# A change to a kernel

A Trainium2 kernel in Tile. Each change is traced through the code before it is run; then its result is given, and at the end why.

## The inputs

From the reference program:

~~~python
D_MODEL = 2048
BATCH = 1
SEQ = 256
DEPTH = 2
CHUNK = 64
Q_BLOCK = 128
N_MIXERS = 2
CONV_WIDTH = 31
N_HEADS = 16
QK_NOPE_DIM = 128
QK_ROPE_DIM = 64
V_HEAD_DIM = 128
Q_LORA_RANK = 512
KV_LORA_RANK = 512
D_FF = 4 * D_MODEL
ROPE_THETA = 10000.0
NORM_EPS = 1e-6
LN_EPS = 1e-5
N_CONV_LAYERS = (DEPTH + 1) // 2
N_MLA_LAYERS = DEPTH // 2
kernel_name = "hybrid_conformer_conv_mla_sqrelu_trunk"
_drawn_inputs = setup_inputs
def setup_inputs(seed: int = 0) -> dict:
    key = jax.random.key(seed)
    ks = iter(jax.random.split(key, 32))
    f32 = jnp.float32
    def dense(shape, fan_in):
        return jax.random.normal(next(ks), shape, f32) * (fan_in ** -0.5)
    def gain(shape):
        return 1.0 + 0.02 * jax.random.normal(next(ks), shape, f32)
    def bias(shape):
        return 0.02 * jax.random.normal(next(ks), shape, f32)
    Nc, Nm, D = N_CONV_LAYERS, N_MLA_LAYERS, D_MODEL
    x = jax.random.normal(next(ks), (BATCH, SEQ, D), f32)
    positions = jnp.broadcast_to(jnp.arange(SEQ, dtype=jnp.int32)[None, :], (BATCH, SEQ))
    return {
        "x": x,
        "positions": positions,
        "norm_mixer_g": gain((DEPTH, D)),
        "norm_mlp_g": gain((DEPTH, D)),
        "conv_w_pw1": dense((Nc, D, 2 * D), D),
        "conv_b_pw1": bias((Nc, 2 * D)),
        "conv_w_dw": dense((Nc, CONV_WIDTH, D), CONV_WIDTH),
        "conv_b_dw": bias((Nc, D)),
        "conv_ln_g": gain((Nc, D)),
        "conv_ln_b": bias((Nc, D)),
        "conv_w_pw2": dense((Nc, D, D), D),
        "conv_b_pw2": bias((Nc, D)),
        "mla_w_in": dense((Nm, D, Q_LORA_RANK + KV_LORA_RANK + QK_ROPE_DIM), D),
        "mla_q_norm_g": gain((Nm, Q_LORA_RANK)),
        "mla_kv_norm_g": gain((Nm, KV_LORA_RANK)),
        "mla_w_q_up": dense((Nm, Q_LORA_RANK, N_HEADS * (QK_NOPE_DIM + QK_ROPE_DIM)), Q_LORA_RANK),
        "mla_w_kv_up": dense((Nm, KV_LORA_RANK, N_HEADS * (QK_NOPE_DIM + V_HEAD_DIM)), KV_LORA_RANK),
        "mla_w_o": dense((Nm, N_HEADS * V_HEAD_DIM, D), N_HEADS * V_HEAD_DIM),
        "mlp_w1": dense((DEPTH, D, D_FF), D),
        "mlp_w2": dense((DEPTH, D_FF, D), D_FF),
        "final_norm_g": gain((D,)),
    }
def setup_inputs(seed=0):
    import zlib
    import numpy as np
    out = dict(_drawn_inputs(seed))
    spreads = {}
    factors = {'norm_mixer_g': 4.019,
     'conv_b_pw1': 4.105,
     'conv_ln_g': 3.94,
     'conv_ln_b': 4.626,
     'conv_b_pw2': 2.671,
     'mla_q_norm_g': 8.0,
     'mla_kv_norm_g': 8.0,
     'final_norm_g': 2.905}
    for name, (base, spread) in spreads.items():
        noise = np.random.default_rng([zlib.crc32(name.encode()), seed]).standard_normal(out[name].shape)
        drawn = base * np.exp(spread * noise) if base else spread * noise
        out[name] = __import__('jax').numpy.asarray(drawn.astype(out[name].dtype))
    for name, factor in factors.items():
        out[name] = (out[name] * factor).astype(out[name].dtype)
    return out
~~~

## The kernel

This version passes the check below. Parts that the changes do not touch are left out, as marked.

~~~python
import math
from contextlib import ExitStack
from fractions import Fraction
import concourse.bass as bass
import concourse.tile as tile
from concourse import mybir
from concourse._compat import with_exitstack
from concourse.masks import make_identity
F32 = mybir.dt.float32
F32R = mybir.dt.float32r
BF16 = mybir.dt.bfloat16
I32 = mybir.dt.int32
AF = mybir.ActivationFunctionType
ALU = mybir.AluOpType
AX = mybir.AxisListType
P = 128
D = 2048
KC = D // P
T = 2
S = T * P
FF = 4 * D
NB = 512
NNB = D // NB
W = 31
PAD = W - 1
H = 16
DN = 128
DR = 64
DV = 128
QR = 512
KR = 512
CHUNK = 64
PARTS = 4
PAD_CONST = 24
PAD_SMALL = 32
PAD_RIGHT = 48
PAD_KV = 8
PAD_O = 56
WB = 6
LOOK = WB // 2 - 1
LAST_PE = 22
SIDE = 2
# ... lines 43 to 57 stand in the diff
LN_EPS = 1e-5
SCALE = (DN + DR) ** -0.5
NEG = -1.0e30
TWO_PI = 2.0 * math.pi
def two_pi_parts(n, bits=6):
    rest = Fraction("6.283185307179586476925286766559005768394338798750")
    parts, lsb = [], Fraction(1, 8)
    for _ in range(n):
        q = (rest // lsb) * lsb
        parts.append(float(q))
        rest -= q
        lsb /= 1 << bits
    return parts
PI_PARTS = two_pi_parts(9)
@with_exitstack
def trunk_kernel(
    ctx: ExitStack,
    tc: tile.TileContext,
    x: bass.AP,
    positions: bass.AP,
    norm_mixer_g: bass.AP,
    norm_mlp_g: bass.AP,
    conv_w_pw1: bass.AP,
    conv_b_pw1: bass.AP,
    conv_w_dw: bass.AP,
    conv_b_dw: bass.AP,
    conv_ln_g: bass.AP,
    conv_ln_b: bass.AP,
    conv_w_pw2: bass.AP,
    conv_b_pw2: bass.AP,
    mla_w_in: bass.AP,
    mla_q_norm_g: bass.AP,
    mla_kv_norm_g: bass.AP,
    mla_w_q_up: bass.AP,
    mla_w_kv_up: bass.AP,
    mla_w_o: bass.AP,
    mlp_w1: bass.AP,
    mlp_w2: bass.AP,
    final_norm_g: bass.AP,
    inv_freq: bass.AP,
    out: bass.AP,
):
    nc = tc.nc
    PSUM = bass.MemoryType.PSUM
    const = ctx.enter_context(tc.tile_pool(name="const", bufs=1))
    main = ctx.enter_context(tc.tile_pool(name="main", bufs=1))
    wpool = ctx.enter_context(tc.tile_pool(name="wpool", bufs=2))
    small = ctx.enter_context(tc.tile_pool(name="small", bufs=2))
    psum, psum_cx = {}, [ExitStack()]
    def repool(name, **banks):
        psum_cx[0].close()
        psum_cx[0] = ExitStack()
        psum.clear()
        for kind, n in banks.items():
            psum[kind] = psum_cx[0].enter_context(tc.tile_pool(name=kind + name, bufs=n, space=PSUM, reuse_waits="tile"))
    ctx.callback(lambda: psum_cx[0].close())
    const.tile([P, PAD_CONST], F32, name="pad_const")
    small.tile([P, PAD_SMALL], F32, tag="pad_small", name="pad_small", bufs=1)
    edge = ctx.enter_context(tc.tile_pool(name="edge", bufs=1, side="right"))
# ... lines 117 to 119 left out
    def nm(s):
        uid[0] += 1
        return f"{s}_{uid[0]}"
    def acc_tile():
        return psum["acc"].tile([P, NB], F32, tag="acc", name=nm("acc"))
    def tr_tile():
        return psum["tr"].tile([P, NB], F32, tag="tr", name=nm("tr")) if "tr" in psum else acc_tile()
    def load(srcs, nj, pool=None):
        shape = [P, nj, sum(src.shape[-1] for src in srcs)]
        if pool is None:
            raw = wpool.tile(shape, F32, tag="raw", name=nm("raw"), bufs=3)
        else:
            raw = pool.tile(shape, F32, tag="more", name=nm("raw"), bufs=1)
        at = 0
# ... lines 134 to 137 left out
    def split_half(raw, h, eng):
        _, nj, cols = raw.shape
        js = slice(h * nj // 2, (h + 1) * nj // 2)
        hi = wpool.tile([P, nj // 2, cols], F32R, tag="hi", name=nm("hi"), bufs=WB)
        lo = wpool.tile([P, nj // 2, cols], F32R, tag="lo", name=nm("lo"), bufs=WB)
        nc.scalar.activation(hi, raw[:, js, :], AF.Copy)
        eng.tensor_tensor(lo, raw[:, js, :], hi.bitcast(F32), op=ALU.subtract)
# ... lines 145 to 147 left out
        parts = [split_half(raw, h, eng) for h in range(2)]
# ... lines 149 to 162 left out
    def hi_part(ps, hi, scale=1.0):
        nc.scalar.activation(hi, ps, AF.Copy, scale=scale)
    def lo_part(ps, hi, lo, scale=None):
        if scale is None:
            nc.vector.tensor_tensor(lo, ps, hi.bitcast(F32), op=ALU.subtract)
        else:
            nc.vector.scalar_tensor_tensor(
                out=lo, in0=ps, scalar=scale, in1=hi.bitcast(F32), op0=ALU.mult, op1=ALU.subtract
# ... lines 171 to 223 left out
    def stage_rows(pool, srcs, queue):
        stage = pool.tile([P, P], F32, tag="stage", name=nm("stage"), bufs=6)
        at = 0
# ... lines 227 to 235 left out
    n_vecs, n_vecs2 = (sum(r for _, r in v) for v in (vec_rows, vec_rows2))
# ... lines 237 to 243 left out
    def right_pool(name, bufs):
        xt_cx[0].close()
        xt_cx[0] = ExitStack()
        return xt_cx[0].enter_context(tc.tile_pool(name=name, bufs=bufs, side="right", reuse_waits="tile"))
    ctx.callback(lambda: xt_cx[0].close())
    def open_xt(name):
        pool = right_pool(name, 1)
        xt[:] = [
            pool.tile([P, KC // NNB, 2 * S], F32R, name=nm("xt")) for _ in range(NNB)
# ... lines 253 to 257 left out
    scratch = main.tile([P, NB], F32, name="scratch")
    xh_kt = lambda k, t: xh(k)[:, t * P : (t + 1) * P]
    xl_kt = lambda k, t: xl(k)[:, t * P : (t + 1) * P]
    def residual_stage(last, gain, r_scale=None):
        ssq = small.tile([P, T, NNB], F32, tag="ssq", name=nm("ssq")) if last else None
        def add(n, ps, t):
            sl = slice(n * NB, (n + 1) * NB)
# ... lines 265 to 267 left out
                nc.vector.scalar_tensor_tensor(
                    out=xs[:, t, sl], in0=ps[t], scalar=r_scale[:, t : t + 1], in1=xs[:, t, sl],
                    op0=ALU.mult, op1=ALU.add,
                )
        def prepare(n, only=None):
            sl = slice(n * NB, (n + 1) * NB)
            if last:
                if gain is not None:
                    for j in range(2):
                        to_T(xs, 4 * n + 2 * j, xh, xl, gain)
                for t in range(T) if only is None else [only]:
                    nc.scalar.activation(scratch, xs[:, t, sl], AF.Square, accum_out=ssq[:, t, n : n + 1])
        return ssq, add, prepare
    def product_A(w, k_lo, nk, hi, lo, add, prepare, blocks=range(NNB), due=(), finish=None, before=None):
        due = list(due)
        for n in blocks:
            ps = [acc_tile() for _ in range(T)]
            n_end = 3 if finish is not None and n == blocks[-1] else 0
            wjs = []
            def products(u, t):
                for j in range(4):
                    k = 4 * u + j
                    mm3(ps[t], hi(k, t), lo(k, t), *wjs[u](j), k == 0, k == nk - 1)
            for u in range(nk // 4):
                wjs.append(load_split([rows(w, k_lo + 4 * u, 4, n * NB, NB)], 4))
                if u < nk // 4 - n_end:
                    for j in range(4):
                        k = 4 * u + j
                        for t in range(T):
                            mm3(ps[t], hi(k, t), lo(k, t), *wjs[u](j), k == 0, k == nk - 1)
                while due:
                    prepare(due.pop(0))
                if u == 0 and n_end:
                    before()
            if n_end:
                for t in range(T):
                    for u in range(nk // 4 - n_end, nk // 4):
                        products(u, t)
                    add(n, ps, t)
                    prepare(n, t)
                    finish(t)
            else:
                for t in range(T):
                    add(n, ps, t)
                due.append(n)
        while due:
            prepare(due.pop(0))
    NPAIR = FF // P // PARTS // 2
    A11, A22, A12, S3, S1, S2, S4 = range(7)
    class Unit:
        def __init__(self, src, nj, chunks):
# ... lines 319 to 331 stand in the diff
            if len(raws) < len(units):
                unit = units[len(raws)]
# ... lines 334 to 339 stand in the diff
                return
            done[0] += 1
            unit, c = chunks[n]
            held = late[:]
            late.clear()
            more = unit.chunks[c].prep(raws[unit], parts.setdefault(unit, {}))
            if more is not None:
                late.append(more)
            for fn in held:
                fn()
            if c == unit.last_read:
                start(homes[unit])
        for home in (None, None, None, pool):
# ... lines 353 to 361 stand in the diff
                    late.pop(0)()
                for fn in todo[: 2 if n < len(chunks) - 1 else None]:
                    todo.remove(fn)
                    fn()
            chunk.run(parts[unit])
            if chunk.now is not None:
                chunk.now()
            todo += chunk.after
        while todo:
            todo.pop(0)()
# ... lines 372 to 378 stand in the diff
            return first_tiles.pop("f", None) or mp.tile([P, 8, P], F32, tag="W", name=nm("W"), bufs=1)
# ... lines 380 to 385 stand in the diff
                    def prep(raw, parts):
                        parts[h] = [a.rearrange("p a (j n) -> p (a j) n", n=P) for a in hi_lo(2)]
                        split_into(parts[h], raw[:, 8 * h : 8 * h + 8, :])
                    def run(parts):
                        if not ps:
                            ps.append(acc_tile())
                        wh, wl = parts.pop(h)
                        for j in range(8):
                            k = 8 * h + j
                            nc.tensor.matmul(ps[0], wh[:, j, :], xhl(k), start=k == 0, stop=False)
                            nc.tensor.matmul(ps[0][:, :S], wl[:, j, :], xh(k), start=False, stop=k == KC - 1)
                    def out():
                        if b == 0:
                            held["u"] = u_tile()
# ... lines 400 to 406 stand in the diff
            def add():
# ... lines 408 to 413 stand in the diff
                    held["f"] = f = f_tile()
                    nc.scalar.activation(f[:, 0:4, :].rearrange("p (b t) n -> p b (t n)", b=2), v, AF.Square)
                    held["src"], shape, tag, n = f[:, 1:8, :], [P, 7, P], "s", N_S
# ... lines 417 to 423 stand in the diff
                    f = held["f"]
                    nc.vector.tensor_tensor(
                        f[:, 4:6, :], f[:, 0:1, :].broadcast_to([P, 2, P]), f[:, 1:3, :], op=ALU.subtract
                    )
                    nc.vector.tensor_tensor(f[:, 6, :], f[:, 1, :], f[:, 5, :], op=ALU.subtract)
                    nc.vector.tensor_tensor(f[:, 7, :], f[:, 3, :], f[:, 6, :], op=ALU.subtract)
# ... lines 430 to 435 stand in the diff
            last_seven = max(sevens)
            last_plain = max(p for p in range(NPAIR) if p not in sevens)
            last = q == PARTS - 1
            if last and not made_stage:
# ... lines 440 to 449 stand in the diff
                    out=xs[:, t, sl], in0=src, scalar=r2[:, t : t + 1], in1=xs[:, t, sl], op0=ALU.mult, op1=ALU.add
                )
            def mm(name, sh, sl, mh, ml, stop):
                if name not in banks:
                    banks[name] = acc_tile()
                mm3(banks[name], sh, sl, mh, ml, name not in seen, stop)
                seen.add(name)
# ... lines 457 to 493 stand in the diff
                    for n in (nb, na):
                        for p, parts in kept:
                            for k in range(2):
                                plain(p, k, parts[k], n, t)
                        xs_add(n, banks[outs[t, n]], t)
                        prepare(n, t)
                    finish(nssq, t)
            def next_prepare():
                if pre:
                    fn, n = pre.pop(0)
                    fn(n)
            def plain_unit(p):
                def chunk(k):
                    def prep(raw, parts):
                        parts[k] = hi_lo(2)
                        split_into(parts[k], raw[:, k, :].rearrange("p (b n) -> p b n", b=2))
                    def run(parts):
                        if tail and p >= NPAIR - 3:
                            if k == 0:
                                kept.append((p, parts))
# ... lines 514 to 522 stand in the diff
                    if k == 1 and p == last_plain and not tail:
                        return Chunk(prep, run, now=end)
                    return Chunk(prep, run, after)
                return [chunk(k) for k in range(2)], 1
# ... lines 527 to 539 stand in the diff
                    parts["one"] = hi_lo(1)
                    nc.vector.tensor_tensor(
                        tt[0], x[0][:, 0:1, :].broadcast_to([P, 2, NB]), x[0][:, 1:3, :], op=ALU.add
                    )
                    split_into(parts["one"], x[0][:, 1:2, :])
                def two(raw, parts):
                    parts["two"] = hi_lo(2)
                    split_into(parts["two"], x[0][:, 2:4, :])
                def t13(raw, parts):
                    parts["t13"] = hi_lo(2)
                    split_into(parts["t13"], tt[0])
                    for i in range(2):
                        nc.vector.tensor_tensor(tt[0][:, i, :], tt[0][:, 0, :], x[0][:, 2 + i, :], op=ALU.add)
                def t24(raw, parts):
# ... lines 554 to 571 stand in the diff
                unit = Unit(rows(w2, 2 * (q * NPAIR + p), 2, na * NB, 2 * NB), 2, chunks)
                unit.last_read = last_read
                made.append(unit)
            return made
        with ExitStack() as cx:
            mp = cx.enter_context(tc.tile_pool(name=f"mp{layer}", bufs=1, reuse_waits="tile"))
            todo, chunks = [], []
            def norm():
                r = rms_rstd(ssq, NNB, D, "n")
                nc.vector.tensor_tensor(r2, r, r, op=ALU.mult)
            def put(unit, cs=None):
                chunks.extend((unit, c) for c in (range(len(unit.chunks)) if cs is None else cs))
            def ups(hs, q):
                end = norm if q == 0 else last_w1 if q == PARTS - 1 else None
                return [
                    unit for p in MADE[layer][q]
                    for unit in up_units(hs, q, p, [end] if p == MADE[layer][q][-1] and end is not None else [])
                ]
            hs, run = {}, ({}, set())
            for unit in ups(hs, 0):
                put(unit)
            for q in range(PARTS):
                now, hs = hs, {}
                more = ups(hs, q + 1) if q < PARTS - 1 else []
# ... lines 596 to 616 stand in the diff
                    if final:
# ... lines 618 to 624 stand in the diff
        cv2 = cx.enter_context(tc.tile_pool(name="cv2", bufs=2, reuse_waits="tile"))
        ln_g = vecs2[:, 0:KC]
        ln_b = vecs2[:, KC : 2 * KC]
        g_q = vecs2[:, 2 * KC : 2 * KC + QR // P]
        g_kv = vecs2[:, 2 * KC + QR // P :]
        NW = W * KC // 4
        w_dw = cv.tile([P, W * KC], F32, name="w_dw")
        vecs_rows = stage_rows(cv, vec_rows, nc.scalar)
        xn = cv.tile([P, T, D], F32, tag="tok", name="xn")
        b2 = cv.tile([P, D], F32, name="b2")
        cn = cv.tile([P, T, D], F32, tag="tok", name="cn")
        sh = cv.tile([P, KC, S], F32R, name="sh")
        sl_ = cv.tile([P, KC, S], F32R, name="sl_")
        stats = cv.tile([P, T, KC // 2, 6], F32, name="stats")
        UC = 2
        NU = UC * KC
        raws, wjs = {}, {}
        def conv_load(n):
            if n < NU:
                c, k = n // UC, n % UC * 8
                raws[n] = load(
                    [rows(conv_w_pw1[0], k, 8, c * P, P), rows(conv_w_pw1[0], k, 8, D + c * P, P)], 8
                )
            elif n < NU + KC // 2:
                raws[n] = load([rows(conv_w_pw2[0], 2 * (n - NU), 2, 0, 2 * NB)], 2)
        def conv_half(n, h):
            if n < NU + KC // 2:
                wjs[n, h] = split_half(raws[n], h, nc.gpsimd if 0 < n + h and (n, h) < (NU + 1, 1) else nc.vector)
        def conv_split(n):
            conv_half(n, 0)
            conv_half(n, 1)
        def conv_w(n, j):
            half = raws[n].shape[1] // 2
            hi, lo = wjs[n, j // half]
            return hi[:, j % half, :], lo[:, j % half, :]
        def conv_mm(c, k0, nk=4):
            for k in range(k0, k0 + nk):
                wh, wl = conv_w(UC * c + k // 8, k % 8)
                for b in range(2):
                    bs = slice(b * P, (b + 1) * P)
                    o = pss[c][b][:, :S]
                    nc.tensor.matmul(o, wh[:, bs], xh(k), start=k == 0, stop=False)
                    nc.tensor.matmul(o, wh[:, bs], xl(k), start=False, stop=False)
                    nc.tensor.matmul(o, wl[:, bs], xh(k), start=False, stop=k == KC - 1)
        pss, ubs, pcs, cas, cts, sides, left = {}, {}, {}, {}, {}, {}, {}
        rest = lambda c: LAST_REST[c - KC + 3] if c > KC - 4 else REST[min(c, 2)]
        n_side = lambda c: LAST_SIDE[c - KC + 3] if c > KC - 4 else SIDE
        tap = lambda c, w: w_dw[:, w * KC + c : w * KC + c + 1]
        def sum_tile():
            return psum["sum"].tile([P, NB], F32, tag="sum", name=nm("sum"))
        def ca_part(c):
# ... lines 676 to 678 left out
        def glu(c):
            ub = ubs[c] = cv2.tile([P, PAD + S], F32, tag="ub", name=nm("ub"), bufs=3)
            (nc.vector if c == KC - 1 else nc.gpsimd).memset(ub[:, 0:PAD], 0.0)
            sg = cv2.tile([P, S], F32, tag="sg", name=nm("sg"), bufs=1)
            va, ga = pss.pop(c)
# ... lines 684 to 688 left out
            else:
                vb = cv2.tile([P, S], F32, tag="vb", name=nm("vb"), bufs=1)
                nc.scalar.activation(vb, va[:, :S], AF.Identity, bias=b_pw1[:, c : c + 1])
                nc.gpsimd.tensor_tensor(ub[:, PAD:], vb, sg, op=ALU.mult)
        def product(c, w):
            pr = cv2.tile([P, S], F32, tag="tp", name=nm("tp"), bufs=sum(LAST_SIDE))
            nc.scalar.activation(pr, ubs[c][:, w : w + S], AF.Copy, scale=tap(c, w))
            return pr
        def diag(c, w):
            dg = cv2.tile([P, P], F32, tag="dg", name=nm("dg"), bufs=LAST_PE)
            nc.scalar.activation(dg, ident, AF.Copy, scale=tap(c, w))
# ... lines 700 to 706 left out
        def start_sum(c):
# ... lines 708 to 714 left out
            else:
                pcs[c] = acc_tile()[:, :S]
                o = sum_tile()[:, :S]
                last_sum.append(o)
# ... lines 719 to 722 left out
            left[c] = list(range(w + n, W))
            left[c].insert(min(JOIN, len(left[c]) - 1), None)
        def side_sum(c):
            ps = sides[c]
            step = 1
            while step < len(ps):
# ... lines 729 to 731 left out
        def dve_tap(c):
            w = left[c].pop(0)
# ... lines 734 to 743 left out
            if not left[c]:
                if c == KC - 1:
                    half = cv2.tile([P, S], F32, tag="half", name=nm("half"), bufs=1)
# ... lines 747 to 755 left out
        def dve_taps(c, fill):
            n, last = 0, turns.get("last")
            lead = 0 if c in (0, KC - 1) else LEAD
            while sum(len(v) for v in left.values()) > rest(c):
# ... lines 760 to 762 left out
                if ready[-1] == KC - 1 and len(left[KC - 1]) == 1 and len(ready) > 1:
                    ready.pop()
                k = next((k for k in ready[:2] if k != last), None)
                if fill and (k is None or n >= FILL_AT[c == KC - 1]):
                    fill.pop(0)()
# ... lines 768 to 773 left out
                last = turns["last"] = k
                n += 1
            while fill:
                fill.pop(0)()
# ... lines 778 to 786 left out
        def ln_stats(c):
            fill = []
            if c % 2 == 1:
                ct = cts[c // 2]
                for t in range(T):
                    fill.append(
                        lambda t=t: nc.vector.bn_stats(stats[:, t, c // 2, :], ct[:, t * S : (t + 1) * S])
                    )
                fill.append(lambda: nc.scalar.activation(
                    cn[:, :, (c - 1) * P : (c + 1) * P], ct.rearrange("p (t n) -> p t n", t=T), AF.Copy
# ... lines 797 to 801 left out
        for i in range(4):
            w_rows.append(cv.tile([P, P], F32, tag="stage", name=nm("stage"), bufs=6))
# ... lines 804 to 808 left out
        with tc.manual_schedule():
# ... lines 810 to 817 left out
            for n in range(NNB):
                nc.vector.bn_stats(xst[:, n, :], xs[:, 0, n * NB : (n + 1) * NB])
# ... lines 820 to 828 left out
            def norm0(n):
                for t in range(T):
                    nc.vector.tensor_scalar(
                        xn[:, t, n * NB : (n + 1) * NB], xs[:, t, n * NB : (n + 1) * NB],
# ... lines 833 to 845 left out
            pss[0] = [acc_tile() for _ in range(2)]
# ... lines 847 to 861 left out
            for c in range(1, KC + 1):
# ... lines 863 to 867 left out
                if c < KC:
                    pss[c] = [acc_tile() for _ in range(2)]
# ... lines 870 to 888 left out
                if c < KC:
                    conv_mm(c, 8)
                    if c > KC - 4:
                        dgs.extend(diag(KC - 1, w) for w in range(len(dgs), min(len(dgs) + 8, LAST_PE)))
# ... lines 893 to 908 left out
            ps2 = [[acc_tile() for _ in range(T)] for _ in range(2)]
            def ln_norm(jj):
                ks = slice(2 * jj * P, (2 * jj + 2) * P)
                for t in range(T):
                    nc.vector.tensor_scalar(
                        cn[:, t, ks], cn[:, t, ks], scalar1=mv[:, t, 0:1], scalar2=rl[:, t : t + 1],
                        op0=ALU.subtract, op1=ALU.mult,
                    )
            def ln_swish(jj):
# ... lines 918 to 932 left out
                nc.scalar.activation(sh[:, ks, :], sp, AF.Copy)
                nc.vector.tensor_tensor(sl_[:, ks, :], sp, sh[:, ks, :].bitcast(F32), op=ALU.subtract)
# ... lines 935 to 942 left out
            for m in range(NP):
# ... lines 944 to 947 left out
                for j in range(2):
                    k = 2 * m + j
                    wh, wl = conv_w(NU + m, j)
                    for b in range(2):
                        bs = slice(b * NB, (b + 1) * NB)
                        for t in range(T):
                            mm3(ps2[b][t], sh_kt(k, t), sl_kt(k, t), wh[:, bs], wl[:, bs], k == 0, k == KC - 1)
# ... lines 955 to 959 left out
                sl = slice(i * NB, (i + 1) * NB)
                nc.vector.tensor_tensor(xs[:, t, sl], xs[:, t, sl], b2[:, sl], op=ALU.add)
        ssq, add, prepare = residual_stage(True, g_mlp[0])
# ... lines 963 to 965 left out
        product_A(conv_w_pw2[0], 0, KC, sh_kt, sl_kt, add, prepare, range(2, NNB), range(2))
    HR = DR // 2
    with tc.tile_pool(name="rt", bufs=1, reuse_waits="tile") as rt:
# ... lines 969 to 982 left out
        def turns(dst, src, unit):
            nc.vector.tensor_scalar(
                dst, src, scalar1=1.0 / (TWO_PI * unit), scalar2=MAGIC, op0=ALU.mult, op1=ALU.add
            )
            nc.vector.tensor_scalar(dst, dst, scalar1=MAGIC, scalar2=unit, op0=ALU.subtract, op1=ALU.mult)
# ... lines 988 to 1018 left out
    with ExitStack() as cx:
        at = cx.enter_context(tc.tile_pool(name="at", bufs=1, reuse_waits="tile"))
        at2 = cx.enter_context(tc.tile_pool(name="at2", bufs=2, reuse_waits="tile"))
        def rope(dst, src, t, nh, eng):
# ... lines 1023 to 1025 left out
            m = [at2.tile([P, 4, HR], F32, tag=f"m{i}", name=nm("m"), bufs=1)[:, :nh, :] for i in range(4)]
# ... lines 1027 to 1030 left out
            eng.tensor_tensor(dst[:, :, 0:HR], m[0], m[1], op=ALU.subtract)
# ... lines 1032 to 1038 left out
        units, pieces = [], {}
        def unit(key, srcs, shape):
            pieces[key] = len(units)
            units.append((srcs, shape))
        for u in range(KC // 2):
            unit(("kv", u), [rows(mla_w_in[0], 2 * u, 2, QR, 2 * NKV)], [P, 2, 2 * NKV])
        for u in range(KC // 4):
            unit(("q", u), [rows(mla_w_in[0], 4 * u, 4, 0, QR)], [P, 4, QR])
        def kv_unit(g, i):
            unit(("kvu", g, i), [rows(mla_w_kv_up[0], 0, NJ, (g * HG + 2 * i) * (DN + DV), 2 * (DN + DV))],
                 [P, NJ, 2 * (DN + DV)])
        def q_units(g):
# ... lines 1051 to 1053 left out
            for u in (qn, qp) if g == 1 else (qp, qn):
                unit(*u)
# ... lines 1056 to 1064 left out
        for m in range(H // 2):
            unit(("o", m), [rows(mla_w_o[0], 2 * m, 2, 0, 2 * NB)], [P, 2, 2 * NB])
        raws, parts = {}, {}
        def u_load(n):
            if n < len(units):
                srcs, shape = units[n]
                raw = raws[n] = wpool.tile(shape, F32, tag="raw", name=nm("raw"), bufs=3)
                for i, src in enumerate(srcs):
# ... lines 1073 to 1076 left out
        def u_split(n, h):
            if n < len(units):
                parts[n, h] = split_half(raws[n], h, nc.vector)
        def w_at(key, j):
            n = pieces[key]
            half = units[n][1][1] // 2
            hi, lo = parts[n, j // half]
            return hi[:, j % half, :], lo[:, j % half, :]
        def start_unit(key, h):
            n = pieces[key]
            pending.append((n + LOOK, h))
        pending = []
        def prefetch(n=9):
            while pending and n > 0:
                n -= 1
                u, h = pending.pop(0)
# ... lines 1093 to 1111 left out
        nc.scalar.activation(kpB[DR:, :], mk[DR:, :], AF.Copy)
        for i in range(2):
            for j in range(HG):
                nc.scalar.activation(qpB[i][DR:, j, :], mq[DR:, :], AF.Copy)
# ... lines 1116 to 1177 left out
        def qp_piece(g, t):
# ... lines 1179 to 1186 left out
            nc.scalar.activation(qr, o.rearrange("p (h n) -> p h n", h=HG), AF.Copy)
# ... lines 1188 to 1190 left out
            later.append([4 if g == 0 else 3, lambda: qp_parts(qp, hl)])
# ... lines 1192 to 1200 left out
        def qp_parts(qp, hl):
            hi_part(qp, hl[:, :, 0, :])
            nc.gpsimd.tensor_tensor(hl[:, :, 1, :], qp, hl[:, :, 0, :].bitcast(F32), op=ALU.subtract)
        def qp_turn(g, m):
# ... lines 1205 to 1216 left out
            nc.scalar.activation(qpAs[g][:, hs, :], o, AF.Copy)
            nc.scalar.activation(qpB[g % 2][:DR, hs, :], o[:DR], AF.Copy)
# ... lines 1219 to 1250 left out
        def weights(h):
            pr, zs = prs[h], zss.pop(h)
# ... lines 1253 to 1256 left out
        def weights_turn(h):
            pr = prs.pop(h)
# ... lines 1259 to 1262 left out
            nc.scalar.activation(pT, pt[:, : 3 * P], AF.Copy)
        def values(h):
            g, i = divmod(h, HG)
            pT = pTs.pop(h)
# ... lines 1267 to 1275 left out
        def o_piece(k):
            m, j = divmod(k, 2)
            if k == 0:
                ps_o.extend([[acc_tile() for _ in range(T)] for _ in range(2)])
            start_unit(("o", m), j)
            wh, wl = w_at(("o", m), j)
            for b in range(2):
                bs = slice(b * NB, (b + 1) * NB)
                for t in range(T):
                    mm3(ps_o[b][t], oh_kt(k, t), ol_kt(k, t), wh[:, bs], wl[:, bs], k == 0, k == H - 1)
        with tc.manual_schedule():
# ... lines 1287 to 1293 left out
            ps = [[acc_tile() for _ in range(2)] for _ in range(T)]
            for k in range(KC):
# ... lines 1296 to 1298 left out
                if k in (4, 8):
                    due.pop(0)()
# ... lines 1301 to 1307 left out
            for t in range(T):
                for i in range(2):
                    nc.scalar.activation(
                        ckv[:, t, i * NKV : (i + 1) * NKV], ps[t][i][:, :NKV], AF.Copy, scale=r[:, t : t + 1]
                    )
            ps = [acc_tile() for _ in range(T)]
            for k in range(KC):
# ... lines 1315 to 1323 left out
                if k == 3:
                    normed(ckv, KR, sq)
                    kps = []
                    for t in range(T):
                        kp = at2.tile([P, 1, DR], F32, tag="kp", name=nm("kp"), bufs=1)
# ... lines 1329 to 1333 left out
                        kps.append(hhl.rearrange("p a b -> p (a b)").bitcast(F32))
# ... lines 1335 to 1338 left out
                if k == 13:
# ... lines 1340 to 1343 left out
                    nc.scalar.activation(kpA, pt[:, :S], AF.Copy)
                    nc.scalar.activation(kpB[:DR, :], pt[:DR, S:], AF.Copy)
            cq = at.tile([P, T, QR], F32, tag="cx", name="cq")
            for t in range(T):
                nc.scalar.activation(cq[:, t, :], ps[t], AF.Copy, scale=r[:, t : t + 1])
            sq = squares(cq, QR)
            gp.append(right_pool("gp", 2))
# ... lines 1351 to 1374 left out
            for g in range(NG):
                for i in range(HG):
                    h = g * HG + i
                    n = -(-len(work) // (HG - i))
                    todo, work = work[:n], work[n:]
                    scores(h)
                    piece(todo.pop(0))
                    prefetch(1)
                    piece(todo.pop(0))
# ... lines 1384 to 1391 left out
                    for w in todo:
# ... lines 1393 to 1407 left out
        ssq, add, prepare = residual_stage(True, g_mlp[1])
# ... lines 1409 to 1411 left out
        product_A(mla_w_o[0], 0, H, oh_kt, ol_kt, add, prepare, range(2, NNB), range(2))
# ... lines 1413 to 1417 left out
    def gained(t, n):
        sl = slice(n * NB, (n + 1) * NB)
        nc.vector.tensor_tensor(xs[:, t, sl], xs[:, t, sl], fin["g"][:, sl], op=ALU.mult)
    def finish(ssq, t):
# ... lines 1422 to 1426 left out
        nc.vector.scalar_tensor_tensor(
            out=part[t], in0=ssq[:, t, n : n + 1], scalar=1.0 / D, in1=part[t], op0=ALU.mult, op1=ALU.add
        )
        n = NNB - 2
        nc.vector.tensor_scalar(v, ssq[:, t, n : n + 1], scalar1=1.0 / D, scalar2=part[t], op0=ALU.mult, op1=ALU.add)
# ... lines 1432 to 1436 left out
        for n in range(NNB):
            ob = xs[:, t, n * NB : (n + 1) * NB]
            if n >= NNB // 2:
                nc.vector.scalar_tensor_tensor(
                    out=ob, in0=ob, scalar=y, in1=fin["g"][:, n * NB : (n + 1) * NB], op0=ALU.mult, op1=ALU.mult
                )
            else:
                nc.scalar.activation(ob, ob, AF.Copy, scale=y)
            nc.sync.dma_start(out[0, t * P : (t + 1) * P, n * NB : (n + 1) * NB], ob)
    part = []
    def before(ssq):
        for t in range(T):
# ... lines 1449 to 1451 left out
            part.append(m)
# ... lines 1453 to 1460 left out
def kernel(**inputs):
# ... lines 1462 to 1468 left out
    for name, a in given.items():
        arrays[f"in_{name}"] = a
        args.append(nc.dram_tensor(f"in_{name}", a.shape, mybir.dt.from_np(a.dtype), kind="ExternalInput").ap())
    args.append(nc.dram_tensor("out_0", (1, S, D), F32, kind="ExternalOutput").ap())
# ... lines 1473 to 1476 left out
~~~

## The check

Each version is built for the chip and then run in the instruction-level simulator with its race detector on. The run must end, and the outputs must be finite and agree with the reference within bounds. A version can fail by a data race, a semaphore race, a deadlock, NaN or inf, wrong values, a read of memory that it has not written, or a refusal by the build. The simulator fills memory that was never written with NaN and refuses most reads of bytes that still belong to an earlier tile. Tile gives a tile its slot at its first write; tiles of one tag take their slots in the order in which the code first writes them, while other ready work may be reordered; a deadlock over slots is found when the kernel is built.

## Change 1, to the kernel above

~~~diff
--- before.py
+++ after.py
@@ -43,15 +43,14 @@
 LAST_SIDE = (3, 6, 4)
 JOIN = 14
 LEAD = 7
-LOOK_UP = 5
 REST = (16, 18, 22)
 LAST_REST = (20, 17, 0)
 FILL_AT = (5, 15)
-MIX, MIX_ALL = (2, 1, 1, 2, 1, 1, 2), (2, 1, 1, 1, 1, 1, 1, 2)
-N_S, N_G = 7, 6
-SEVENS = tuple(((3, 4, 5, 6, 7),) * 3 + (last,) for last in ((0, 2, 4), (0, 2)))
-MADE = tuple(((0, 3, 1, 4, 2, 5, 6, 7),) * 3 + (last,) for last in ((0, 1, 2, 3, 5, 4, 6, 7), range(8)))
-LATE_G = ((6, 7), (5, 6, 7))
+ORDERS = "STSTSTOSTSTSTSTT", "TSTSTSTOSTSTSTST"
+N_S, N_G = 9, 2
+SEVENS = tuple(((0, 1, 3, 4, 5, 6, 7),) * 3 + (last,) for last in ((0, 2, 4), (0, 2)))
+MADE = tuple((range(8),) * 3 + (last,) for last in ((0, 2, 1, 3, 4, 5, 6, 7),) * 2)
+LATE_G = ((3, 5, 6, 7), (3, 4, 5, 6, 7))
 N_WARM = 14
 N_WARM_LN = (8, 26, 14)
 EPS = 1e-6
@@ -319,13 +318,13 @@
             self.src, self.nj, self.chunks = src, nj, chunks
     class Chunk:
         def __init__(self, prep, run, after=(), now=None):
-            self.prep, self.run, self.after, self.now, self.tight = prep, run, after, now, False
+            self.prep, self.run, self.after, self.now = prep, run, after, now
     def hi_lo(n):
         return [wpool.tile([P, n, NB], F32R, tag=c, name=nm(c), bufs=WB) for c in ("hi", "lo")]
     def split_into(parts, src):
         nc.scalar.activation(parts[0], src, AF.Copy)
         nc.vector.tensor_tensor(parts[1], src, parts[0].bitcast(F32), op=ALU.subtract)
-    def stream(chunks, todo, pool):
+    def stream(chunks, todo, blocked, pool):
         units = list(dict.fromkeys(unit for unit, _ in chunks))
         raws, parts, late, homes = {}, {}, [], {}
         def start(home):
@@ -334,6 +333,9 @@
                 homes[unit] = home
                 raws[unit] = load([unit.src], unit.nj, home)
         done = [0]
+        def next_step():
+            if todo and (todo[0] not in blocked or blocked[todo[0]]()):
+                todo.pop(0)()
         def prep():
             n = done[0]
             if n == len(chunks):
@@ -353,9 +355,9 @@
             start(home)
         for n, (unit, c) in enumerate(chunks):
             chunk = unit.chunks[c]
-            while done[0] < min(n + (LOOK_UP if chunk.tight else WB), len(chunks)):
-                if todo:
-                    todo.pop(0)()
+            while done[0] < min(n + WB, len(chunks)):
+                for _ in range(2 if len(todo) > 4 else 1):
+                    next_step()
                 prep()
             if done[0] == len(chunks):
                 while late:
@@ -372,7 +374,7 @@
     def mlp(layer, ssq, next_gain, finish=None, before=None, last_w1=None):
         w1, w2 = mlp_w1[layer], mlp_w2[layer]
         r2 = small.tile([P, T], F32, tag="r2", name=nm("r2"))
-        made_stage, pre, first_tiles = [], [], {}
+        made_stage, pre, first_tiles, blocked, n_s, sums_left = [], [], {}, {}, [0], []
         def u_tile():
             return first_tiles.pop("u", None) or mp.tile([P, 2, 2 * S], F32, tag="U", name=nm("U"), bufs=2)
         def f_tile():
@@ -380,6 +382,7 @@
         def up_units(hs, q, p, extra):
             sevens = SEVENS[layer][q]
             held = {}
+            large = p in sevens or (q == PARTS - 1 and p in LATE_G[layer])
             def up_unit(b):
                 ps = []
                 def chunk(h):
@@ -400,7 +403,7 @@
                         nc.scalar.activation(held["u"][:, b, :], ps[0], AF.Copy)
                     if h == 0:
                         return Chunk(prep, run)
-                    return Chunk(prep, run, [add, square, forms, part] + extra if b == 1 else [], now=out)
+                    return Chunk(prep, run, [add, lambda: None, square, forms, part] + extra if b == 1 else [], now=out)
                 unit = Unit(rows(w1, 0, KC, ((q * NPAIR + p) * 2 + b) * P, P), KC, [chunk(h) for h in range(2)])
                 unit.last_read = 1
                 return unit
@@ -408,6 +411,7 @@
                 v = held["u"][:, :, :S]
                 nc.vector.tensor_tensor(v, v, held["u"][:, :, S:], op=ALU.add)
             def square():
+                n_s[0] += large
                 v = held["u"][:, :, :S]
                 nc.scalar.activation(v, v, AF.Relu)
                 if p in sevens:
@@ -417,7 +421,7 @@
                 else:
                     nc.scalar.activation(v, v, AF.Square)
                     held["src"], shape = v, [P, 2, S]
-                    tag, n = ("s", N_S) if q == PARTS - 1 and p in LATE_G[layer] else ("g", N_G)
+                    tag, n = ("s", N_S) if large else ("g", N_G)
                 held["hl"] = [mp.tile(shape, F32R, tag=tag + c, name=nm(tag + c), bufs=n) for c in "hl"]
             def forms():
                 if p in sevens:
@@ -430,6 +434,8 @@
             def part():
                 hs[p] = held["hl"]
                 split_into(hs[p], held["src"])
+            if large:
+                blocked[square] = lambda: n_s[0] < N_S and not (p in sevens and sums_left)
             return [up_unit(b) for b in range(2)]
         def down_units(hs, q, n2, held, final):
             sevens = SEVENS[layer][q]
@@ -440,10 +446,11 @@
                 made_stage.append(residual_stage(True, next_gain, r2))
             nssq, _, prepare = made_stage[0] if last else (None, None, None)
             na, nb = 2 * n2, 2 * n2 + 1
+            ends = (1, nb), (1, na), (0, nb), (0, na)
             banks, seen = held
             outs = {(1, nb): "P2", (1, na): "Q3", (0, nb): "P4", (0, na): "Q0"}
             tail = last and n2 == NNB // 2 - 1 and finish is not None
-            kept = []
+            kept, kept_uv = [], []
             def xs_add(n, src, t):
                 sl = slice(n * NB, (n + 1) * NB)
                 nc.vector.scalar_tensor_tensor(
@@ -457,37 +464,31 @@
             def plain(p, k, part, n, t):
                 gh, gl = (a[:, k, t * P : (t + 1) * P] for a in hs[p])
                 bs = n - na
-                mm(outs[t, n], gh, gl, part[0][:, bs, :], part[1][:, bs, :], (final or (t, n) == (0, na)) and p == last_plain and k == 1)
+                mm(outs[t, n], gh, gl, part[0][:, bs, :], part[1][:, bs, :], (last or (t, n) == (0, na)) and p == last_plain and k == 1)
             def early():
-                while todo:
-                    todo.pop(0)()
-                s1, s5 = (a[:, i, :] for a in [u_tile()] for i in range(2))
-                uv = mp.tile([P, 2, NB], F32, tag="W", name=nm("W"), bufs=1)
-                u, v = uv[:, 0, :], uv[:, 1, :]
+                u, v = (kept_uv[0][:, i, :] for i in range(2))
                 def first():
-                    nc.scalar.activation(s1, banks["P1"], AF.Copy)
-                    nc.scalar.activation(s5, banks["Q5"], AF.Copy)
-                    nc.vector.tensor_tensor(u, s1, banks["Q6"], op=ALU.subtract)
+                    nc.vector.tensor_tensor(u, u, banks["Q6"], op=ALU.subtract)
                     nc.vector.tensor_tensor(v, u, banks["Q7"], op=ALU.subtract)
                 def second():
-                    xs_add(nb, s1, 1)
+                    xs_add(nb, banks["P1"], 1)
                     xs_add(nb, v, 0)
                 def third():
-                    nc.vector.tensor_tensor(u, s5, u, op=ALU.subtract)
-                    nc.vector.tensor_tensor(v, s5, v, op=ALU.subtract)
+                    nc.vector.tensor_tensor(u, banks["Q5"], u, op=ALU.subtract)
+                    nc.vector.tensor_tensor(v, banks["Q5"], v, op=ALU.subtract)
                 def fourth():
+                    sums_left.clear()
                     xs_add(na, u, 1)
                     xs_add(na, v, 0)
                 return [first, second, third, fourth]
             def end():
-                if not final:
+                if not last:
                     xs_add(na, banks.pop("Q0"), 0)
                     seen.remove("Q0")
                     return
                 for t, n in ((0, nb), (1, nb), (1, na), (0, na)):
                     xs_add(n, banks[outs[t, n]], t)
-                if last:
-                    pre.extend((prepare, n) for n in (na, nb))
+                pre.extend((prepare, n) for n in (na, nb))
             def finale():
                 before(nssq)
                 for t in range(T):
@@ -514,9 +515,8 @@
                             if p == last_plain and k == 1:
                                 finale()
                             return
-                        for t in range(T):
-                            for n in (na, nb):
-                                plain(p, k, parts[k], n, t)
+                        for t, n in ends:
+                            plain(p, k, parts[k], n, t)
                     after = []
                     if p == NPAIR - 2 and last and n2 == NNB // 2 - 1:
                         after = [next_prepare]
@@ -527,13 +527,30 @@
             def seven_unit(p):
                 x, tt = [], []
                 gh_gl = lambda f: (a[:, f, :] for a in hs[p])
+                closing = final and p == last_seven
                 def run(names):
                     def fn(parts):
                         for name, f, key, i in names:
                             part = parts[key]
                             mm(name, *gh_gl(f), part[0][:, i, :], part[1][:, i, :],
-                               final and p == last_seven and name in ("P1", "Q5", "Q6", "Q7"))
+                               closing and (not last or name in ("P1", "Q5", "Q6", "Q7")))
                     return fn
+                def close_one():
+                    sums_left.append(n2)
+                    kept_uv.append(mp.tile([P, 2, NB], F32, tag="W", name=nm("W"), bufs=1))
+                    nc.scalar.activation(kept_uv[0][:, 0, :], banks["P1"], AF.Copy)
+                def close_two():
+                    for t, n in ((1, nb), (1, na)):
+                        xs_add(n, banks[outs[t, n]], t)
+                def close_four():
+                    while todo and last:
+                        todo.pop(0)()
+                    first, *others = early()
+                    if not last:
+                        xs_add(nb, banks["P4"], 0)
+                    todo[:0] = [first, *others]
+                def leave():
+                    n_s[0] -= 1
                 def one(raw, parts):
                     x.append(raw.rearrange("p j (b n) -> p (j b) n", b=2))
                     tt.append(mp.tile([P, 2, NB], F32, tag="T", name=nm("T"), bufs=1))
@@ -554,18 +571,17 @@
                     parts["t24"] = hi_lo(2)
                     return lambda: split_into(parts["t24"], tt[0])
                 return [
-                    Chunk(one, run([("P1", A11, "one", 0)])),
-                    Chunk(two, run([("Q3", S4, "two", 0), ("P2", A12, "two", 1)])),
+                    Chunk(one, run([("P1", A11, "one", 0)]), now=close_one if closing else None),
+                    Chunk(
+                        two, run([("Q3", S4, "two", 0), ("P2", A12, "two", 1)]),
+                        now=close_two if closing and not last else None,
+                    ),
                     Chunk(t13, run([("Q5", S1, "t13", 0), ("Q7", S3, "t13", 1)])),
                     Chunk(
                         t24, run([("Q6", S2, "t24", 0), ("P4", A22, "t24", 1)]),
-                        now=todo_early if final and p == last_seven else None,
+                        now=(close_four if closing else leave if not last and n2 == q % 2 else None),
                     ),
                 ], 2
-            def todo_early():
-                first, *others = early()
-                first()
-                todo[:0] = others
             made = []
             for p in range(NPAIR):
                 chunks, last_read = seven_unit(p) if p in sevens else plain_unit(p)
@@ -596,21 +612,13 @@
                 for n2 in ((0, 1) if q % 2 else (1, 0)):
                     final = q == PARTS - 1 or n2 == 1 - q % 2
                     units = down_units(now, q, n2, run, final)
-                    order = SEVENS[layer][q]
-                    plain = [p for p in range(NPAIR) if p not in order]
+                    sevens = [p for p in SEVENS[layer][q]]
+                    plain = [p for p in range(NPAIR) if p not in sevens]
                     if more:
-                        halves = [(units[p], cs) for p in order for cs in ((0, 1), (2, 3))]
-                        mix = MIX if final else MIX_ALL
-                        for n in mix:
-                            put(more.pop(0))
-                            chunks[-1][0].chunks[1].tight = n == 1
-                            for unit, cs in halves[:n]:
-                                put(unit, cs)
-                            del halves[:n]
-                        for i, p in enumerate(plain):
-                            if i == 1 and final:
-                                put(more.pop(0))
-                            put(units[p])
+                        for c in ORDERS[not final]:
+                            put(more.pop(0) if c == "T" else units[(sevens if c == "S" else plain).pop(0)])
+                        if not final:
+                            assert not more and not sevens and not plain
                     else:
                         for unit in units:
                             put(unit)
@@ -618,7 +626,7 @@
                         run = ({}, set())
             with tc.manual_schedule():
                 first_tiles.update(u=u_tile(), f=f_tile())
-                stream(chunks, todo, mp)
+                stream(chunks, todo, blocked, mp)
             return made_stage[0][0], [lambda fn=fn, n=n: fn(n) for fn, n in pre]
     with ExitStack() as cx:
         cv = cx.enter_context(tc.tile_pool(name="cv", bufs=1, reuse_waits="tile"))
~~~

### Trace

1. Hunks in diff order.
 - Constants: `ORDERS` replaces `MIX`; `N_S, N_G = 9, 2`; new `SEVENS`, `MADE`, `LATE_G`. These set tags "s" and "g" in `mp`.
 - `Chunk` loses `tight`. `stream` gains `blocked` and `next_step`, with one or two todo steps per prep.
 - `up_units`: `large`, the counter `n_s`, a no-op in `after`, and `blocked[square]`.
 - `down_units`: `ends`, `kept_uv` (tag "W"), `sums_left`; `early` no longer takes a "U" tile; `end` splits on `last`.
 - `seven_unit`: `closing`, `close_one`, `close_two`, `close_four`, `leave`, touching PSUM banks P1, P2, P4, Q3, Q5, Q6 and Q7.
 - The order loop now interleaves whole units.

2. Do the orders consume exactly what exists? "STSTSTOSTSTSTSTT" has 7 S, 1 O, 8 T. "TSTSTSTOSTSTSTST" has the same counts. For q < 3, `sevens` is (0,1,3,4,5,6,7), plain is [2], and `more` holds 16 units. Two passes take 8+8 T, so `assert not more and not sevens and not plain` holds.

3. Space. "s" is [P,7,P], 3584 B, for h and l. Before: 2*(7*3584+6*2048) = 74752. After: 2*(9*3584+2*2048) = 72704. A large plain tile [P,2,S] is 2048 B and fits an "s" slot. `kept_uv` is 4096 B, the size of the "W" tile. Total falls.

4. Can the "s" slots deadlock? `part` writes them, so the matmuls of the earlier holder of the slot it takes must be done first. Entering q with 7 large tiles live, n_s is 7. In the final pass pairs 0, 1, 2, 3 of q+1 are made: pair 0 takes n_s to 8, pair 1 to 9, pair 2 is "g", pair 3's `square` fails `n_s[0] < N_S`. The nonfinal pass has n2 = q % 2 (q=0: order (1,0), final is 1, then 0), which matches `leave if not last and n2 == q % 2`. S0's `leave` is called after `chunk.run` of its t24, the last read of hs[0], giving 8; pair 3 proceeds. Five large pairs (3 to 7) meet seven leaves. For q=3, layer 0 has large {0,2,3,4,5,6,7} and layer 1 the same seven; `MADE` begins 0, 2, 1, so again two large, one "g", then a blocked one. "g" holds the current plain pair plus the next: two slots suffice, since the older one is released after the nonfinal O.

5. Does a blocked head starve "U" (two slots)? Pair 3 holds one while blocked. Pair 4's `out` at the first nonfinal T takes pair 2's slot. Pair 2's five steps are queued before S7, whose four preps run 2+1+1+1 when the list has 5 entries. So they are issued. Pair 5's `out` follows S0, T, S1, T: after S0's `leave`, the T and S1 preps offer at least six steps for square, forms and part of pair 3, while pair 4's steps come after them. Pair 3's U is then released. Pair 6 comes after S1's `leave` has let pair 4 go, a unit or more before it is needed.

6. Does `hs[p]` exist whenever a seven runs? Pair 7's steps are queued after the final T of a nonfinal pass, and seven 7 runs last in the next pass, 38 chunks later; in q=3, pair 7 is the eighth unit. Norm is in the same list at q=0, and its first use of `r2` is the O unit, after S0, S1, S3. That order is safe.

7. "W" has one slot, shared by `f` and `kept_uv`. If `close_one` were issued with an `f` whose `part` is still queued, ACT would wait on its own later instruction. In the final pass pair 1 is queued after T(1b); S5, T, S6, T give 12 preps for 5 steps, so its `part` is issued before S7. Pair 2 (pair 1 for q=3) is plain and leaves W alone. Pair 3 is blocked by n_s, and `sums_left` also holds back any seven until `fourth`. Conversely, `fourth` clears `sums_left` at issue of its last two W reads, so the later `f` write follows. In q=3 the last seven `f` belongs to pair 4 (layer 0) or 2 (layer 1), made far earlier. The second `kept_uv` in q=3 comes after the first's four steps: 6 or more plain chunks separate them.

8. Tag "T" has one slot. In `prep`, `more = unit.chunks[c].prep(...)` precedes `for fn in held`, so a seven directly after a seven would write `tt` before the held t24 split is issued. Are any two S adjacent? Neither string has "SS"; final ends T, nonfinal begins and ends T; in q=3 sevens 0, 2, 4 have plain units between. The hazard does not arise.

9. Slots "hi"/"lo": before run n, preps reach n+5, six live, and WB is 6. Dropping the limit of 5 stays at six; the held t24 split writes one chunk late but inside the six. Raw: `last_read` is 2 for a seven; its final read of `x[0]` is in t13's prep, before `start`.

10. PSUM banks. The pool size is left out; the count of open banks is what can be compared. Sevens open seven, and a T's `ps` makes eight, closed by `out` straight after. At O, Q0 is the eighth, placed last by `ends`, and `end` evicts it and pops it at once (`if not last`). The earlier order reached the same eight. At closing, `close_two` evicts Q3 and P2, `close_four` P4, before three T units; the four prepended steps go during those T's preps, before S0 reopens P1. None of those prepended steps is in `blocked`.

11. Values. For a nonlast final: P2, Q3 in `close_two`, P4 in `close_four`, Q0 in `end`, and P1, Q5, Q6, Q7 through `early`. Each is stopped: `closing and (not last or ...)` on the last seven, Q0 on the plain. In `last`, `end` or the tail adds all four outs after last_plain 7, stopped by `last`. Algebra: u = P1−Q6, v = u−Q7, then Q5−u and Q5−v, as before. Each new vector operation has one PSUM tensor, within the Trainium skill's PSUM limit of one PSUM tensor input for VectorE. P1 stays readable for `second` because no plain product touches it.

12. Stream end, q=3, n2=1, layer 0: after closing, six chunks remain; one step by prep, then two per chunk by the `todo[: 2 ...]` line, so `fourth` precedes `end` and the returned `prepare`. Layer 1 closes at p=2 with more room. `close_four` there empties `todo`, ignoring `blocked`, but the remaining squares are plain and n_s is at most 7.

13. Weighing. No ordering, slot or value fault was found. The riskiest new access is `close_one` writing the lone "W" slot; it is closed by pair 1's `part` being issued twelve preps earlier and by `not (p in sevens and sums_left)`. The remaining doubt is the lines left out, chiefly the PSUM pool size. The forecast is a pass.

Verdict before the run: it passes the check (chance of passing: 84 in 100).

### Result

The version passed the check.

## Why change 1 passed

A near version deadlocked:

~~~text
DeadlockException: Deadlock detected!
Tile W_1319_8296 (needed by I-8297, InstActivation from kernel.py::419) is waiting for a slot of tag 'W' of pool 'mp0' (bufs=1); all of that tag's slots are held by W_1318_8293.
Tile raw_1326_8319 (needed by I-8320, InstDMACopy from kernel.py::134) is waiting for a slot of tag 'more' of pool 'mp0' (bufs=1); all of that tag's slots are held by raw_1292_8145.
If the tiles on a line above must be live at the same time, raise bufs= for their tag or give some of them another tag.
  line 1479, in kernel: with tile.TileContext(nc) as tc:
~~~

From that version to this one:

~~~diff
--- before.py
+++ after.py
@@ -50,5 +50,5 @@
 N_S, N_G = 9, 2
 SEVENS = tuple(((0, 1, 3, 4, 5, 6, 7),) * 3 + (last,) for last in ((0, 2, 4), (0, 2)))
-MADE = tuple((range(8),) * 3 + (last,) for last in ((0, 1, 2, 3, 5, 4, 6, 7), range(8)))
+MADE = tuple((range(8),) * 3 + (last,) for last in ((0, 2, 1, 3, 4, 5, 6, 7),) * 2)
 LATE_G = ((3, 5, 6, 7), (3, 4, 5, 6, 7))
 N_WARM = 14
@@ -375,5 +375,5 @@
         w1, w2 = mlp_w1[layer], mlp_w2[layer]
         r2 = small.tile([P, T], F32, tag="r2", name=nm("r2"))
-        made_stage, pre, first_tiles, blocked, n_s = [], [], {}, {}, [0]
+        made_stage, pre, first_tiles, blocked, n_s, sums_left = [], [], {}, {}, [0], []
         def u_tile():
             return first_tiles.pop("u", None) or mp.tile([P, 2, 2 * S], F32, tag="U", name=nm("U"), bufs=2)
@@ -436,5 +436,5 @@
                 split_into(hs[p], held["src"])
             if large:
-                blocked[square] = lambda: n_s[0] < N_S
+                blocked[square] = lambda: n_s[0] < N_S and not (p in sevens and sums_left)
             return [up_unit(b) for b in range(2)]
         def down_units(hs, q, n2, held, final):
@@ -478,4 +478,5 @@
                     nc.vector.tensor_tensor(v, banks["Q5"], v, op=ALU.subtract)
                 def fourth():
+                    sums_left.clear()
                     xs_add(na, u, 1)
                     xs_add(na, v, 0)
@@ -536,4 +537,5 @@
                     return fn
                 def close_one():
+                    sums_left.append(n2)
                     kept_uv.append(mp.tile([P, 2, NB], F32, tag="W", name=nm("W"), bufs=1))
                     nc.scalar.activation(kept_uv[0][:, 0, :], banks["P1"], AF.Copy)
~~~

The single "W" slot is the weak place: `close_one` takes it for `kept_uv` and holds it until `fourth`, while a seven's `square` takes it for `f`.

In a final pass the third pair's steps enter `todo` right before S7. The prep before S7's first run issues `add` and the no-op; `close_one` follows its matmuls, and the next step is `square`. So the third pair must not be a seven. For q < 3 it is pair 2, absent from `SEVENS`. For q = 3, `(0, 2, 1, 3, 4, 5, 6, 7)` makes it pair 1, plain in both layers.

The near version's layer 0 order made pair 2 third, a seven of q = 3. Its message fits: `W_1319_8296`, wanted by an `InstActivation`, waits on `W_1318_8293`. The adjacent numbers, with no "hi", "lo" or "s" tile between, make the holder `kept_uv`: an `f` is followed at once by its own two "s" names. The readers of `kept_uv` stand on VectorE behind this pair's `forms`, which reads the `f` that the waiting activation has yet to write. The "more" line is likely a consequence.

`not (p in sevens and sums_left)` would also hold such a square back until `fourth`. Either repair alone: not run.

The rule, from the message and the stated slot rule: a tile waits until its tag has a free slot. VectorE's strict FIFO is from the Trainium skill's PSUM page.

On a chip. No chip run of this version is shown, and a pass in the simulator leaves that open.

The trace in hindsight. The forecast was right. Step 7 decided it: "Pair 2 (pair 1 for q=3) is plain and leaves W alone" is what the near version violates.

Step 13 is false in "issued twelve preps earlier". Pair 1's five steps are queued twelve preps before S7; with 2+1+1+1 steps per prep, `part` goes at the fourth, eight preps before S7. The conclusion stands.

Step 10 rested on the left-out PSUM pool size; the pass settles that the banks suffice under the check.

To carry over. When a one-slot tag is shared by a held temporary and queued producer steps, replay the queue step by step around the holder's first write, for each production order in the tables, including the last group's different one.
